# A change to a kernel

A Trainium2 kernel in raw Bass. Each change is traced through the code before it is run; then its result is given, and at the end why.

## The inputs

From the reference program:

~~~python
D_MODEL = 1024
BATCH = 1
SEQ = 512
DEPTH = 1
CHUNK = 64
GMLP_BLOCK = 128
GMLP_WIDTH = D_MODEL
GMLP_GROUPS = 8
GMLP_GROUP_DIM = GMLP_WIDTH // GMLP_GROUPS
MLSTM_HEADS = 4
MLSTM_HEAD_DIM = 256
MLSTM_WIDTH = MLSTM_HEADS * MLSTM_HEAD_DIM
CONV_K = 4
FFN_DIM = 4 * D_MODEL
EPS = 1e-6
OFF_U = 0
OFF_V = OFF_U + GMLP_WIDTH
OFF_Q = OFF_V + GMLP_WIDTH
OFF_K = OFF_Q + MLSTM_WIDTH
OFF_MV = OFF_K + MLSTM_WIDTH
OFF_O = OFF_MV + MLSTM_WIDTH
OFF_I = OFF_O + MLSTM_WIDTH
OFF_F = OFF_I + MLSTM_HEADS
OFF_GA = OFF_F + MLSTM_HEADS
OFF_GB = OFF_GA + D_MODEL
IN_COLS = OFF_GB + D_MODEL
_first_inputs = first_inputs
_narrow_inputs = first_inputs
DEPTH_2 = 2
HEAD_DIM = 64
A_HEADS = 4
DILATED_PATTERNS = ((128, 1), (512, 4), (2048, 16))
WIN_BLOCK = 64
B_HEADS = 8
MLA_Q_LORA = 384
MLA_KV_LORA = 256
MLA_NOPE = 64
MLA_ROPE = 32
MLA_V = 64
ROPE_THETA = 10000.0
C_HEADS = 4
DIFF_QK = 32
DIFF_V = 64
D_FF = 2816
QUERY_BLOCK = 128
NEG_INF = -1e30
def setup_inputs(seed=0):
    out = dict(first_inputs(seed))
    for name, value in second_inputs(seed + 1).items():
        if name != "x":
            out[name + "_2"] = value
    return out
def setup_inputs(seed=0):
    import zlib
    import numpy as np
    out = dict(_drawn_inputs(seed))
    spreads = {}
    factors = {'conv_b': 6.487,
     'ffn1_norm_2': 8.0,
     'mix_norm_2': 8.0,
     'mla_q_norm_2': 8.0,
     'mla_w_uq_2': 5.788,
     'mla_kv_norm_2': 8.0,
     'diff_lambda_q1_2': 8.0,
     'diff_lambda_k1_2': 8.0,
     'diff_lambda_q2_2': 8.0,
     'diff_lambda_k2_2': 8.0,
     'diff_head_norm_2': 41.789,
     'ffn2_norm_2': 8.0,
     'final_norm_2': 8.061}
    for name, (base, spread) in spreads.items():
        noise = np.random.default_rng([zlib.crc32(name.encode()), seed]).standard_normal(out[name].shape)
        drawn = base * np.exp(spread * noise) if base else spread * noise
        out[name] = __import__('jax').numpy.asarray(drawn.astype(out[name].dtype))
    for name, factor in factors.items():
        out[name] = (out[name] * factor).astype(out[name].dtype)
    return out
~~~

## The kernel

This version passes the check below. Parts that the changes do not touch are left out, as marked.

~~~python
import math
from contextlib import ExitStack
import numpy as np
import concourse.bass as bass
from concourse import mybir
F32 = mybir.dt.float32
I32 = mybir.dt.int32
ACT = mybir.ActivationFunctionType
ALU = mybir.AluOpType
AX_X = mybir.AxisListType.X
P = 128
S = 512
ST = S // P
D = 1024
# ... lines 15 to 76 left out
    for layer in range(LAYERS):
# ... lines 78 to 80 left out
    for name, layer, n, groups in phases:
# ... lines 82 to 156 left out
def turn_uses():
# ... lines 158 to 161 left out
    for layer in range(LAYERS):
        for n in range(ATT_STEPS + 7):
# ... lines 164 to 167 left out
            if pair_ending(n - 4) is not None:
                use((layer, "norm", pair_ending(n - 4)), "act")
# ... lines 170 to 179 left out
def build(nc: bass.Bass, A: dict, out: bass.AP):
    with ExitStack() as ctx:
# ... lines 182 to 184 left out
        def sem(name):
            if name not in names:
                names[name] = ctx.enter_context(nc.semaphore(name))
            return names[name]
        h = sb("h", [P, DT, S])
        xn = sb("xn", [P, DT, S])
        ring = sb("ring", [P, RING, SLOT_UNITS * UNIT])
        cols = sb("cols", [P, N_COLS])
        rs = sb("rs", [P, S])
        consts = sb("consts_sb", [P, N_CONSTS, P])
        stat = sb("stat", [P, 64])
        mod = sb("mod", [P, 48])
        arena = sb("arena", [P, 33792])
        ps = ctx.enter_context(nc.psum_tensor("ps", [P, 8, S], F32))
        ident, swap, ones = consts[:, IDENT, :], consts[:, SWAP, :], consts[:, ONES, :]
        def part(at, tiles, width=S):
            return arena[:, at:at + tiles * width].rearrange("p (t s) -> p t s", t=tiles)
        merged = part(0, 8)
        qf = part(4096, 8)
        kf = part(8192, 8)
        mv = part(12288, 4, D)
        so = part(16384, 8)
        tmp = part(20480, 4)
        first_sq = part(4096, 8)
        neg_m = part(22528, 4)
        e_mt = part(24576, 4)
        def cell_w(hd, j):
            at = (30720, 32000, 26624, 28672)[hd] + (0, 512, 896, 1152)[j]
            return arena[:, at:at + S - j * P]
        v_tok = part(4096, 4, D)
        first_v = part(8192, 2, 4 * S)
        gu = kf
        ws_t = part(12288, GROUPS, P)
        bs_row = part(13312, GROUPS, P)
        mix_base = part(14336, GROUPS, P)
        hid1 = part(0, FF_TILES)
        rows = arena[0:4, 26624:26624 + 8 * S].rearrange("p (t s) -> p t s", t=8)
        wif = arena[:, 0:DT * 36].rearrange("p (k m) -> p k m", k=DT)
        gate_b = sb("gate_b", [4, 2])
        gain_a = stat[:, 48:56]
        r_col = stat[:, 56:60]
        eps_col = stat[:, 0:1]
        c_row = arena[:, 15360:16384]
        gain1 = stat[:, 8:16]
        gain2 = stat[:, 16:24]
        x1_t = arena[:, 22528:26624].rearrange("p (j q s) -> p j q s", j=4, q=4)
        gate1 = arena[:, 32768:33536].rearrange("p (b s) -> p b s", b=3)
        a_col = stat[:, 24:40].rearrange("p (t h) -> p t h", t=ST)
        mv_mean = stat[:, 40:56].rearrange("p (t h) -> p t h", t=ST)
        ssq = sb("ssq", [P, S])
        nrm = sb("nrm", [P, 3, ST])
        bn = sb("bn", [P, ST, 2, 6])
        bn_mv = sb("bn_mv", [P, ST, 2])
        cell_rows = nc.dram_tensor("cell_rows", (HEADS, 2, S), F32, kind="Internal").ap()
        hid2 = part(0, F_TILES)
        hid_t = arena[:, 11264:19712].rearrange("p (j q s) -> p j q s", j=3, q=F_HALF)
        xn_t = arena[:, 19712:23808].rearrange("p (j q s) -> p j q s", j=4, q=4)
        rq = arena[:, 23808:24320]
        square_of = part(27392, 2)
        gate_w = arena[:, 26624:27392].rearrange("p (b s) -> p b s", b=3)
        gate_out = arena[:, 14336:15104].rearrange("p (b s) -> p b s", b=3)
        up_w = sb("up_w", [P, 1, S])
        hid1_t = arena[:, 16384:25600].rearrange("p (j q s) -> p j q s", j=3, q=12)
        xn1_t = [arena[:, at:at + 4 * HALF].rearrange("p (q s) -> p q s", q=4) for at in (25600, 27392, 28416)]
        sums = arena[:, 29696:33792].rearrange("p (c w) -> p c w", c=2)
        proj = part(0, 14)
        v_ac = part(7168, ST)
        v_b = part(9216, ST)
        q_b = part(11264, B_HEADS)
        k_b = part(15360, B_HEADS)
        probs = part(19456, 6)
        mixed = [proj[:, 10, :], proj[:, 11, :], proj[:, 12, :], arena[:, 26624:27136], proj[:, 7, :], proj[:, 8, :],
                 proj[:, 13, :], proj[:, 6, :]]
        qr = xn[:, 2:4, :]
        def prob(unit):
            return probs[:, unit % 8, :] if unit % 8 < 6 else qr[:, unit % 2, :]
        def bias_a(n):
            if n == 3:
                return proj[:, Q_IN:Q_IN + 2, :]
            at = (4, 6, 0)[WINDOW_AT[n]]
# ... lines 265 to 270 stand in the diff
        lam_in = sb("lam_in", [P, LAYERS, 4, 32])
        lam_w = sb("lam_w", [P, 32])
        lam_s = sb("lam_s", [P, 4])
        pos_i = arena[:, 28416:28416 + S + ST].bitcast(I32)
        probs_t = [arena[:, at:at + ST * S].rearrange("p (t s) -> p t s", t=ST) for at in (29696, 31744, 0, 22528)]
        minima = sb("minima", [P, 8])
        sums_p = sb("sums_p", [P, 2, 2, ST])
        inv_p = sb("inv_p", [P, 2, 2, ST])
        other = sb("other", [P, 2, 3, ST])
        def sums_of(chunk_number):
            if chunk_number >= FIRST_PAIRS:
                return sums[:, chunk_number % 2, :]
            at = ((16384, 18432) if chunk_number < 8 else (12288, 30720))[chunk_number % 2]
            return arena[:, at:at + 4 * S]
        def summed(chunk_number, product):
            if chunk_number < FIRST_PAIRS:
                return sem("pool_summed"), 4 * chunk_number + "dcbf".index(product) + 1
            return sem("summed"), chunk_number - FIRST_PAIRS + 1
        def gate_of(number):
            if SEVENS[number][0] == "out2":
                return gate_out
            return gate1 if number < FIRST_PAIRS else gate_w
        def out_t(j, q):
            at = 7168 + HALF * (3 * q + j) if 3 * q + j < 8 else 4608 if q == 2 else 11264 + HALF * j
            return arena[:, at:at + HALF]
        def chunk(name, c, it, per_it, layer):
            at = CHUNK_AT[name, it * per_it + c]
            return at % RING, at // RING + layer * (LAYER_CHUNKS // RING)
        def bank(name, t, it, per_it, layer):
            at = TILE_AT[name, it * per_it + t]
            return at % BANKS, at // BANKS + layer * (LAYER_TILES // BANKS)
        def wait(eng, name, value):
            if not (isinstance(value, int) and value <= 0):
                eng.wait_ge(sem(name), value)
        def wait_chunk(pe, name, c, it=0, per_it=0, layer=0):
            slot, before = chunk(name, c, it, per_it, layer)
            pe.wait_ge(sem(f"landed{slot}"), 16 * before + 16)
        def wait_bank(pe, name, t, it=0, per_it=0, layer=0):
            b, before = bank(name, t, it, per_it, layer)
            wait(pe, f"evacuated{b}", before)
        def wait_evacuated(eng, name, t, it=0, per_it=0, layer=0):
            b, before = bank(name, t, it, per_it, layer)
            eng.wait_ge(sem(f"evacuated{b}"), before + 1)
        def evacuated_count(name, t, layer=0):
            b, before = bank(name, t, 0, 0, layer)
            return sem(f"evacuated{b}"), before + 1
        def evacuated(name, t):
            return sem(f"evacuated{TILE_AT[name, t] % BANKS}")
        def bank_ap(name, t, layer=0):
            return ps[:, TILE_AT[name, t] % BANKS + (BANKS if name in ("mix", "uq", "turn", "uk", "uv") else 0), :]
        def joins(n):
            return sum(1 for m in range(n) if step(m)[0] == "C")
        def turn_bank(key):
            return ps[:, TURN_BANKS[TURN[key][0] % 3], :]
        def wait_turn_bank(pe, key):
            at = TURN[key][0]
            if at > 2:
                engine, n = TURN_READS[at - 3]
                pe.wait_ge(sem(f"turns_{engine}"), n + 1)
        def wait_turned(eng, key):
            eng.wait_ge(sem("turned"), TURN[key][0] + 1)
        def wait_turn_read(eng, key):
            _, engine, n = TURN[key]
            eng.wait_ge(sem(f"turns_{engine}"), n + 1)
        def last_turn(layer, j, u):
            return max((k for k in TURN if k[:2] == (layer, "turn") and k[3] == u and pair_of(k[2]) == j),
                       key=lambda k: TURN[k][0])
        def steps(eng, total, per_body, body, peel=0):
            full = total // per_body
            for it in range(full):
                body(it, range(per_body))
            if total % per_body:
                body(full, range(total % per_body))
        def wait_tile(eng, name, u, it=0, layer=0):
            K, upc, total, per = SHAPES[name]
            it, u = it + u // per, u % per
            unit = u * K + K - 1
            if (unit + 1) % upc == 0:
                slot, before = chunk(name, unit // upc, it, per * K // upc, layer)
                eng.wait_ge(sem(f"used{slot}"), before + 1)
# ... lines 351 to 354 left out
        def pe_product(pe, name, moving, layer=0, between=None):
# ... lines 356 to 375 left out
        def pe_token_product(pe, name, half, tile_base, layer=0, between=None):
# ... lines 377 to 391 left out
        def wait_token_tile(eng, name, half, st, layer=0, halves=2):
# ... lines 393 to 479 left out
        def _(pool):
# ... lines 481 to 513 left out
            for hd in range(HEADS):
                for which, places in enumerate((neg_m, e_mt)):
                    row = cell_rows[hd:hd + 1, which, :].to_broadcast([P, S])
# ... lines 517 to 532 left out
            def bias(layer, n):
# ... lines 534 to 536 left out
                every = dist[:, n % ST:n % ST + 1, :].to_broadcast([P, 2, S])
                nc.gpsimd.tensor_tensor(bias_a(n), bias_a(n), every, ALU.add).then_inc(sem("biases"), 1)
            pool.wait_ge(sem("xg"), DT)
            nc.gpsimd.dma_start(pos_i, A["pos"]).then_inc(sem("in_pos"), 16)
            for layer in range(LAYERS):
# ... lines 542 to 546 left out
                for hd in range(B_HEADS):
                    at = 32 if hd % 2 else 64
                    nc.gpsimd.dma_start(k_b[at:at + 32, hd, :], proj[at:at + 32, PE_IN, :]).then_inc(sem("k_placed"), 16)
# ... lines 550 to 569 left out
        def _(pe):
# ... lines 571 to 680 left out
            def spread_rows(st):
                if st == 1:
                    pe.wait_ge(sem("rows_ready"), 1)
                    pe.wait_ge(sem("pair_taken"), FIRST_PAIRS)
                    for i in range(ST):
                        mm = nc.tensor.matmul(ps[:, 7, i * HEADS:(i + 1) * HEADS], rows[:, 2, i * P:(i + 1) * P],
                                              ident[0:HEADS, 0:HEADS], start=True, stop=True)
# ... lines 688 to 812 left out
            def end_turn(place, blocks, done=True):
                half, st = place
                at = end_bank(half, st)
                for block in blocks:
                    u = END_TILES[half][block]
                    mm = nc.tensor.transpose(ps[:, at, block * P:(block + 1) * P], xn[:, u, st * P:(st + 1) * P], ident)
# ... lines 819 to 832 left out
            def end_last():
# ... lines 834 to 838 left out
                end_sums(square_of[:, 0, :])
                pe.wait_ge(sem("sq_made"), end_squares + 8)
                end_sums(square_of[:, 1, :], last=True).then_inc(sem("nrm_sum"), 1)
# ... lines 842 to 871 left out
            for layer in range(LAYERS):
                ffn("a", 3 * layer, layer)
                def turn_keys(bank0):
                    pe.wait_ge(sem("projected"), 14 * layer + PE_IN + 1)
                    nc.tensor.matmul(ps[:, bank0 + 3, :], swap, proj[:, PE_IN, :], start=True, stop=True)\
# ... lines 877 to 928 left out
                            elif final:
                                mm.then_inc(sem("first_tokens"), 1)
                token_pair(0)
                token_pair(1)
                pe.wait_ge(sem("pair_taken"), SEVEN_AT["in_v", layer, 0] + 1)
                pe.wait_ge(sem("q_normed"), Q_TILES * layer + Q_TILES)
                pe_product(pe, "uq", lambda k: proj[:, Q_IN + k, :], layer, turn_queries)
                pe.wait_ge(sem("kv_normed"), KV_TILES * layer + KV_TILES)
                wait_chunk(pe, "ukv", 0, layer=layer)
                slot = chunk("ukv", 0, 0, 0, layer)[0]
                for t in range(4):
                    wait_bank(pe, "uk", t, layer=layer)
                    for k in range(KV_TILES):
                        w = ring[:, slot, (t * KV_TILES + k) * UNIT:(t * KV_TILES + k + 1) * UNIT]
                        mm = nc.tensor.matmul(bank_ap("uk", t), w, proj[:, KV_IN + k, :], start=(k == 0),
                                              stop=(k == KV_TILES - 1))
                    mm.then_inc(sem("uk_tile"), 1)
                for t in range(ST):
                    wait_bank(pe, "uv", t, layer=layer)
                    for k in range(KV_TILES):
                        w = ring[:, slot, (8 + 4 * k) * UNIT:(12 + 4 * k) * UNIT]
                        mm = nc.tensor.matmul(bank_ap("uv", t), proj[:, KV_IN + k, t * P:(t + 1) * P], w,
                                              start=(k == 0), stop=(k == KV_TILES - 1))
                    mm.then_inc(sem("uv_tile" if t < ST - 1 else f"used{slot}"), 1)
                def scores(n):
                    kind, g, i = step(n)
                    if n == 0:
                        pe.wait_ge(sem("projected"), 14 * layer + 14)
                        wait_evacuated(pe, "turn", 1, layer=layer)
                        for t in range(ST):
                            wait_evacuated(pe, "uv", t, layer=layer)
                        pe.wait_ge(sem("v_scaled"), layer + 1)
                    if n > 1:
                        name = "exps" if step(n - 2)[0] == "B" else "minima"
                        pe.wait_ge(sem(name), UNITS_2 * layer + 2 * (n - 2) + 2)
                    if kind == "B" and i == 0 and g == 0:
                        pe.wait_ge(sem("zeros"), 4 * layer + 4)
                        pe.wait_ge(sem("k_placed"), 16 * B_HEADS * (layer + 1))
                        pe.wait_ge(sem("q_placed"), 16 * B_HEADS * (layer + 1))
                    qs = slice(i * P, (i + 1) * P)
                    for u in range(2):
                        if kind == "A":
                            r = slice(64 * u, 64 * u + 64)
                            q, k = proj[r, QA_IN + g, qs], proj[r, KA_IN + g, :]
                        elif kind == "C":
                            r = slice(64 * (g % 2) + 32 * u, 64 * (g % 2) + 32 * u + 32)
                            q, k = proj[r, QC_IN + g // 2, qs], proj[r, KC_IN + g // 2, :]
                        else:
                            q, k = q_b[:, 2 * g + u, qs], k_b[:, 2 * g + u, :]
                        mm = nc.tensor.matmul(ps[:, 2 * (n % 2) + u, :], q, k, start=True, stop=True)
                    mm.then_inc(sem("scores"), 1)
                def turn(n):
                    kind, _, i = step(n)
                    for u in ((i % 2,) if kind == "C" else (0, 1)):
                        unit = 2 * n if kind == "C" else 2 * n + u
                        if kind == "C":
                            pe.wait_ge(sem("joined"), 16 * layer + joins(n) + 1)
                        else:
                            pe.wait_ge(sem("exps"), UNITS_2 * layer + unit + 1)
                        wait_turn_bank(pe, (layer, "turn", n, u))
                        for kt in range(ST):
                            mm = nc.tensor.transpose(turn_bank((layer, "turn", n, u))[:, kt * P:(kt + 1) * P],
                                                     prob(unit)[:, kt * P:(kt + 1) * P], ident)
                        mm.then_inc(sem("turned"), 1)
                def weigh(j):
                    kind, g = PAIRS[j]
                    wait(pe, "mixed", 8 * layer + j)
                    for u in range(2):
                        wait_turn_read(pe, last_turn(layer, j, u))
                    for kt in range(ST):
                        for u in range(2):
                            if kind == "A":
                                v = v_ac[:, kt, 64 * (2 * g + u):64 * (2 * g + u) + 64]
                            elif kind == "C":
                                v = v_ac[:, kt, 256 + 64 * (g - 1 + u):256 + 64 * (g - 1 + u) + 64]
                            else:
                                v = v_b[:, kt, 64 * (2 * g + u):64 * (2 * g + u) + 64]
                            mm = nc.tensor.matmul(ps[64 * u:64 * u + 64, 6, :], v, probs_t[2 * (j % 2) + u][:, kt, :],
                                                  start=(kt == 0), stop=(kt == ST - 1))
                    mm.then_inc(sem("weighed"), 1)
# ... lines 1009 to 1018 stand in the diff
                    wait_turn_bank(pe, (layer, "head", c))
                    nc.tensor.matmul(turn_bank((layer, "head", c)), consts[:, HEAD_ONES, :], head_tmp[:, 0, :],
                                     start=True, stop=True).then_inc(sem("turned"), 1)
                for n in range(ATT_STEPS + 7):
                    if n < ATT_STEPS:
                        scores(n)
                    if 0 <= n - 3 < ATT_STEPS:
                        turn(n - 3)
                    if pair_ending(n - 4) is not None:
                        weigh(pair_ending(n - 4))
                    if head_pair(n - 7) is not None:
                        head_sums(head_pair(n - 7))
                for p in range(DOWN_PAIRS):
                    seven("out2", layer, p, UP_QUADS, out2_operand,
                          (lambda product, quad: (sem("out_sums"), 4 * layer + quad + 1)) if p == 0 else None,
                          "aefdcbg" if p == 0 else "aebdgcf", by_quads=p == 0)
                ffn("b", 3 * layer + 2, layer)
            end_last()
        @block.scalar
        def _(act):
            def take_first(number):
                act.wait_ge(sem("pair_a"), number + 1)
                wait(act, "pair_taken", number)
                nc.scalar.activation(gate_of(number)[:, 2, :], ps[:, 4 * half_of(number) + 3, 0:HALF], ACT.Copy)\
                    .then_inc(sem("first_taken"), 1)
            def first_pairs(name, places, function, used=None):
                n = dict(FIRST_PRODUCTS)[name]
                for p in range(n):
                    number = SEVEN_AT[name, 0, p]
                    take_first(number)
                    act.wait_ge(sem("pair_taken"), number + 1)
                    if used is not None:
                        wait(act, used, 2 * p - 2)
                    made = (gate1[:, 0:2, :].rearrange("p o s -> p (o s)"), up_w[:, 0, :])
                    for i in range(2):
                        nc.scalar.activation(places(2 * p + i), made[i], function).then_inc(sem("first_read"), 1)
            nc.scalar.preload_act_table(ACT.Silu)
            for t, engine in FIRST_SQUARES:
                if engine == "act":
                    act.wait_ge(sem(f"in_x{t // 4}"), 16)
                    nc.scalar.activation(first_sq[:, t, :], h[:, t, :], ACT.Square).then_inc(sem("first_sq_act"), 1)
            act.wait_ge(sem("in_c"), 16)
            nc.scalar.activation(c_row, c_row, ACT.Silu).then_inc(sem("c_act"), 1)
            nc.scalar.preload_act_table_set("natural_log_exp_and_others")
            act.wait_ge(sem("eps_set"), 1)
            act.wait_ge(sem("first_sum"), 1)
            nc.scalar.activation(rs[:, :], ps[:, 6, :], ACT.Ln, bias=eps_col, scale=1.0 / D)
            act.drain()
            nc.scalar.activation(rs[:, :], rs[:, :], ACT.Exp, scale=-0.5).then_inc(sem("first_root"), 1)
            for k in range(DT):
                act.wait_ge(sem("gain_col"), k + 1)
                act.wait_ge(sem("normed"), k + 1)
                nc.scalar.activation(xn[:, k, :], xn[:, k, :], ACT.Identity, bias=mod[:, k:k + 1],
                                     scale=gain1[:, k:k + 1]).then_inc(sem("xn1"), 1)
            def gelu_tiles(half):
                for st in range(ST):
                    t = ST * half + st
                    if t == ST - 1:
                        act.wait_ge(sem("v_first"), 1)
                    else:
                        wait_token_tile(act, "v", half, st)
                    nc.scalar.activation(v_tok[:, st, half * S:(half + 1) * S], bank_ap("v", t), ACT.Gelu_apprx_tanh)\
                        .then_inc(evacuated("v", t), 1)
            nc.scalar.preload_act_table(ACT.Gelu_apprx_tanh)
            gelu_tiles(0)
            nc.scalar.preload_act_table_set("natural_log_exp_and_others")
            act.wait_ge(sem("f_abs"), 1)
            nc.scalar.activation(rows[:, 2, :], rows[:, 2, :], ACT.Exp, scale=-1.0)
            act.drain()
            nc.scalar.activation(rows[:, 2, :], rows[:, 2, :], ACT.Ln, bias=1.0).then_inc(sem("f_log"), 1)
            act.wait_ge(sem("lam_dots"), 2 * LAYERS)
            nc.scalar.activation(lam_s[:, :], lam_s[:, :], ACT.Exp).then_inc(sem("lam_exp"), 1)
            act.wait_ge(sem("m_rows"), 1)
            nc.scalar.activation(rows[:, 5, :], rows[:, 5, :], ACT.Exp, scale=-1.0).then_inc(sem("rows_ready"), 1)
            gelu_tiles(1)
            act.wait_ge(sem("v_var"), 1)
            nc.scalar.activation(nrm[:, 2, :], nrm[:, 1, :], ACT.Sqrt).then_inc(sem("v_root"), 1)
            first_pairs("u", lambda t: gu[:, t, :], ACT.Gelu_apprx_tanh)
            first_pairs("ga", lambda t: tmp[:, t % 4, :], ACT.Sigmoid, "ga_used")
            first_pairs("o", lambda t: so[:, t, :], ACT.Sigmoid)
# ... lines 1099 to 1169 left out
            for p in range(DOWN_PAIRS):
# ... lines 1171 to 1177 left out
                for i, u in enumerate((p, p + 4)):
                    at = SQUARES["a", 0] + 4 * p + 2 * i
                    first, second = (xn[:, 3, :], xn[:, 7, :]) if p < 3 else (square_of[:, 0, :], square_of[:, 1, :])
# ... lines 1181 to 1197 left out
            def ffn(tag, layer, gain):
# ... lines 1199 to 1215 left out
                for p in range(DOWN_PAIRS):
                    take_first(SEVEN_AT["down_" + tag, layer, p])
                    base = SQUARES[("m", layer) if tag == "a" else ("a", layer + 1)]
                    if (tag, layer, p) == ("b", LAYERS - 1, DOWN_PAIRS - 1):
                        for i, u in enumerate((p + 4, p)):
                            act.wait_ge(sem("h_made"), DT * (at + 1) + 2 * p + i + 1)
                            act_square(act, base + 2 * p + i, square_of[:, i, :], h[:, u, :])
# ... lines 1223 to 1225 left out
                    for i, u in enumerate((p, p + 4)):
                        act_square(act, base + 2 * p + i, square_of[:, i, :], h[:, u, :])
# ... lines 1228 to 1230 left out
            for layer in range(LAYERS):
                ffn("a", layer, gain_of("mix", layer))
                def square_in(name, t):
                    act.wait_ge(sem("projected"), 14 * layer + t + 1)
                    q = SQUARES[name, layer] + t - (KV_IN if name == "kv" else Q_IN)
                    act_square(act, q, square_of[:, t % 2, :], proj[:, t, :])
# ... lines 1237 to 1276 left out
                def exps(n):
                    kind, g, i = step(n)
                    j = pair_of(n)
                    for u in range(2):
# ... lines 1281 to 1283 left out
                        if kind == "C":
                            total = sums_p[:, j % 2, g % 2, i:i + 1] if u == 0 else other[:, g % 2, 0, i:i + 1]
                        else:
                            total = sums_p[:, j % 2, u, i:i + 1]
# ... lines 1288 to 1290 left out
                def turned(n):
# ... lines 1292 to 1296 left out
                    nc.scalar.activation(dst, turn_bank((layer, "turn", n, 0)).rearrange("p (t s) -> p t s", t=ST), ACT.Copy)\
                        .then_inc(sem("turns_act"), 1)
                def spread(j):
                    wait_turned(act, (layer, "norm", j))
                    wait(act, "mixed", 8 * layer + j - 1)
                    nc.scalar.activation(spread_inv[:, j % 2, :], turn_bank((layer, "norm", j)), ACT.Copy)\
                        .then_inc(sem("turns_act"), 1)
# ... lines 1304 to 1306 left out
                def head_root(c):
                    wait_turned(act, (layer, "head", c))
                    nc.scalar.activation(head_tmp[:, 1, :], turn_bank((layer, "head", c)), ACT.Ln, bias=eps_col,
                                         scale=1.0 / 64).then_inc(sem("turns_act"), 1)
# ... lines 1311 to 1324 left out
                for p in range(DOWN_PAIRS):
# ... lines 1326 to 1328 left out
                    for i, u in enumerate((p, p + 4)):
                        act_square(act, SQUARES["b", layer] + 2 * p + i, square_of[:, i, :], h[:, u, :])
# ... lines 1331 to 1340 left out
        def _(dve):
# ... lines 1342 to 1371 left out
            def two(ap):
                return ap.rearrange("p (o s) -> p o s", o=1).to_broadcast([P, 2, HALF])
# ... lines 1374 to 1508 left out
            nc.vector.reciprocal(nrm[:, 1, :], nrm[:, 0, :]).then_inc(sem("v_var"), 1)
# ... lines 1510 to 1515 left out
            for g in range(GROUPS):
                dve.wait_ge(sem("mix_tile"), g + 1)
                base = mix_base[:, g:g + 1, :].to_broadcast([P, ST, P])
# ... lines 1519 to 1599 left out
            def cell_out(hd):
# ... lines 1601 to 1613 left out
                nc.vector.reciprocal(e_mt[:, hd, :], e_mt[:, hd, :]).then_inc(sem("cell_recip"), 1)
# ... lines 1615 to 1693 left out
            for p in range(DOWN_PAIRS):
# ... lines 1695 to 1711 left out
                for i in range(2):
                    at = SQUARES["a", 0] + 4 * p + 2 * i
                    first, second = (xn[:, 3, :], xn[:, 7, :]) if p < 3 else (square_of[:, 0, :], square_of[:, 1, :])
# ... lines 1715 to 1745 left out
            pos_r, turns = square_of[:, 0, :], square_of[:, 1, :]
# ... lines 1747 to 1793 left out
            def ffn(tag, layer, idx):
# ... lines 1795 to 1831 left out
                for p in range(DOWN_PAIRS):
# ... lines 1833 to 1848 left out
                    for i in range(2):
                        dve_add_square(dve, base + 2 * p + i, square_of[:, i, :])
            for layer in range(LAYERS):
# ... lines 1852 to 1859 left out
                def add_in(name, t):
                    q = SQUARES[name, layer] + t - (KV_IN if name == "kv" else Q_IN)
                    dve_add_square(dve, q, square_of[:, t % 2, :])
                for p in range(IN_PAIRS):
                    number = SEVEN_AT["in", layer, p]
                    if p == 0:
                        row("m")
                    elif p == 5:
                        rope(proj[:, PE_IN, :], 3 * layer + 1, 4 * half_of(number) + 3, square_of[:, 0, :])\
                            .then_inc(sem("roped"), 1)
                    take_pair_of_tiles(number)
                    next_sums(SEVEN_CHUNK_AT["in", layer, 0] + p + 2)
                    if p == 0:
                        wait_root("m")
                        for st in range(ST):
                            at = nc.vector.tensor_tensor_reduce(rq[:, 0:P], rs[:, st * P:(st + 1) * P], ident, 1.0, 0.0,
                                                                ALU.mult, ALU.add, r_col[:, st:st + 1])
                            dve.drain()
                    dve.drain()
                    for t, made in ((2 * p, first_tile()), (2 * p + 1, up_w[:, 0, :])):
                        by = {QC_IN: ("q_c", 0), QC_IN + 1: ("q_c", 1), QA_IN: ("q_a", 0), QA_IN + 1: ("q_a", 1)}.get(t)
                        by = cols[:, COL1[by[0]] + by[1]:COL1[by[0]] + by[1] + 1] if by is not None else 1.0
                        nc.vector.scalar_tensor_tensor(proj[:, t, :], made, by, rs[:, :], ALU.mult, ALU.mult)\
                            .then_inc(sem("projected"), 1)
                    dve.drain()
                    if p == 1:
                        for t in range(Q_TILES):
                            add_in("q", t)
                    elif p == 2:
                        row("q")
                        for t in range(KV_IN, KV_IN + KV_TILES):
                            add_in("kv", t)
                        wait_root("q")
                        for t in range(Q_TILES):
                            nc.vector.scalar_tensor_tensor(proj[:, Q_IN + t, :], proj[:, Q_IN + t, :], col("qn", t), rq,
                                                           ALU.mult, ALU.mult).then_inc(sem("q_normed"), 1)
                        dve.drain()
                    elif p == 3:
                        row("kv")
                        wait_root("kv")
                        for t in range(KV_TILES):
                            nc.vector.scalar_tensor_tensor(proj[:, KV_IN + t, :], proj[:, KV_IN + t, :], col("kvn", t), rq,
                                                           ALU.mult, ALU.mult).then_inc(sem("kv_normed"), 1)
                for t in range(2):
                    take_pair_of_tiles(SEVEN_AT["in_v", layer, t])
                    dve.drain()
                    for n in range(2):
                        for half, made in ((0, gate_w[:, n, :]), (1, up_w[:, 0, side(n)])):
                            last = nc.vector.tensor_scalar(v_ac[:, t + 2 * n, side(half)], made,
                                                           r_col[:, t + 2 * n:t + 2 * n + 1], None, ALU.mult)
                    if t:
                        last.then_inc(sem("v_scaled"), 1)
                    dve.drain()
                for t in range(2):
                    b = BANKS + bank("turn", t, 0, 0, layer)[0]
                    rope(qr[:, t, :], 3 * layer + 2 + t, b, square_of[:, t, :]).then_inc(evacuated("turn", t), 1)
                def least(n):
                    kind, g, i = step(n)
                    dve.wait_ge(sem("scores"), ATT_STEPS * layer + n + 1)
                    if n == 3:
                        dve.wait_ge(sem("q_placed"), 16 * B_HEADS * (layer + 1))
                    for u in range(2):
                        unit = 2 * n + u
                        src, out_min = ps[:, 2 * (n % 2) + u, :], minima[:, unit % 8:unit % 8 + 1]
                        if kind == "A":
                            a = A_STEPS.index(n)
                            dve.wait_ge(sem("biases"), 2 * ST * layer + a + 1)
                            last = nc.vector.tensor_tensor_reduce(prob(unit), src, bias_a(a)[:, u, :],
                                                                  SLOPES[2 * (2 * g + u)], 3.0e38, ALU.add, ALU.min, out_min)
                        elif kind == "C":
                            last = nc.vector.tensor_tensor_reduce(prob(unit), src, dist[:, i, :],
                                                                  SLOPES[2 * g + 1], 3.0e38, ALU.add, ALU.min, out_min)
                        else:
                            last = nc.vector.tensor_reduce(out_min, src, AX_X, ALU.max, negate=True)
                        last.then_inc(sem("minima"), 1)
                def join(n):
                    _, g, i = step(n)
                    dve.wait_ge(sem("exps"), UNITS_2 * layer + 2 * n + 2)
                    one = sums_p[:, pair_of(n) % 2, g % 2, i:i + 1]
                    total, inv, by = (other[:, g % 2, x, i:i + 1] for x in range(3))
                    nc.vector.reciprocal(inv, total)
                    dve.drain()
                    nc.vector.scalar_tensor_tensor(by, one, col("neg_lam"), inv, ALU.mult, ALU.mult)
                    dve.drain()
                    first, second = prob(2 * n), prob(2 * n + 1)
# ... lines 1945 to 1951 stand in the diff
                        return
                    wait_turned(dve, (layer, "turn", n, 1))
                    dst = probs_t[2 * (pair_of(n) % 2) + (g % 2 if kind == "C" else 1)][:, :, i * P:(i + 1) * P]
                    nc.vector.tensor_copy(dst, turn_bank((layer, "turn", n, 1)).rearrange("p (t s) -> p t s", t=ST))\
                        .then_inc(sem("turns_dve"), 1)
                def mix(j):
                    dve.wait_ge(sem("weighed"), 8 * layer + j + 1)
                    wait_turn_read(dve, (layer, "norm", j))
                    nc.vector.tensor_tensor(mixed[MIX_ORDER[j]], ps[:, 6, :], spread_inv[:, j % 2, :], ALU.mult)\
                        .then_inc(sem("mixed"), 1)
                def out_sums(q):
                    low, high = mixed[OUT_ROWS[q]], mixed[OUT_ROWS[q + 4]]
                    b11, b12, b21, b22 = (t[:, half:half + HALF] for t in (low, high) for half in (0, HALF))
                    t3, t2, t4 = (out_t(j, q) for j in range(3))
                    dve.drain()
                    nc.vector.tensor_tensor(t3, b22, b12, ALU.subtract)
                    dve.drain()
                    nc.vector.tensor_tensor(b12, b12, b11, ALU.subtract)
                    dve.drain()
                    nc.vector.tensor_tensor(t2, b22, b12, ALU.subtract)
                    dve.drain()
                    nc.vector.tensor_tensor(t4, b21, t2, ALU.subtract).then_inc(sem("out_sums"), 1)
                def head_norm(c):
                    dve.wait_ge(sem("head_root"), 2 * layer + c + 1)
                    nc.vector.scalar_tensor_tensor(mixed[6 + c], mixed[6 + c], col("head"),
                                                   head_tmp[:, 1, :], ALU.mult, ALU.mult).then_inc(sem("heads_normed"), 1)
                for n in range(ATT_STEPS + 9):
                    if n < ATT_STEPS:
                        least(n)
                    if 0 <= n - 1 < ATT_STEPS and step(n - 1)[0] == "C":
                        join(n - 1)
                    if pair_ending(n - 1) is not None:
                        invert(pair_ending(n - 1), n - 1)
                    if 0 <= n - 3 < ATT_STEPS:
                        turned(n - 3)
                    if pair_ending(n - 5) is not None:
                        mix(pair_ending(n - 5))
                    if head_pair(n - 9) is not None:
                        head_norm(head_pair(n - 9))
                    if n - ATT_STEPS in OUT_SUMS_AT:
                        out_sums(OUT_SUMS_AT.index(n - ATT_STEPS))
                    if n - ATT_STEPS in (3, 6):
                        next_sums(SEVEN_CHUNK_AT["out2", layer, (n - ATT_STEPS) // 3 - 1])
                dve.drain()
                out0 = SEVEN_CHUNK_AT["out2", layer, 0]
                for p in range(DOWN_PAIRS):
                    take_pair_of_tiles(SEVEN_AT["out2", layer, p])
                    dve.drain()
                    made = gate_out[:, 0:2, :].rearrange("p o s -> p (o s)")
                    nc.vector.tensor_tensor(h[:, p, :], h[:, p, :], made, ALU.add).then_inc(sem("h_mixed"), 1)
                    nc.vector.tensor_tensor(h[:, p + 4, :], h[:, p + 4, :], up_w[:, 0, :], ALU.add)\
                        .then_inc(sem("h_mixed"), 1)
                    if p < DOWN_PAIRS - 1:
                        next_sums(out0 + p + 2)
                    quad_sums(3 * layer + 2, p)
                    if p == DOWN_PAIRS - 1:
                        next_sums(out0 + p + 2)
                    for i in range(2):
                        dve_add_square(dve, SQUARES["b", layer] + 2 * p + i, square_of[:, i, :])
                ffn("b", layer, 3 * layer + 3)
            dve.wait_ge(sem("nrm_sum"), N_LAST + 1)
            nc.vector.tensor_scalar(nrm[:, 0, :], ps[:, end_bank(0, 3), 0:ST], 1.0 / D, EPS, ALU.mult, ALU.add)
            dve.drain()
            nc.vector.reciprocal(nrm[:, 1, :], nrm[:, 0, :]).then_inc(sem("nrm_recip"), 1)
            dve.wait_ge(sem("nrm_root"), N_LAST + 1)
            for n, (place, engine) in enumerate(END_BANKS):
                if engine == "dve":
                    dve.wait_ge(sem("end_turned"), n + 1)
                    nc.vector.tensor_scalar(end_row(*place), ps[:, end_bank(*place), :], nrm[:, 2, place[1]:place[1] + 1], None,
                                            ALU.mult).then_inc(sem("result_dve"), 1)
def columns(v):
    return np.ascontiguousarray(v.reshape(-1, P).T)
def units(w, order, upc):
    K = w.shape[0] // P
    w = w[:, order].reshape(K, P, -1, P).transpose(2, 0, 1, 3).reshape(-1, upc, P, P)
    return np.ascontiguousarray(w.transpose(0, 2, 1, 3).reshape(-1, P, upc * P))
def quads(w, pairs, groups):
    K = w.shape[0] // P
    t = w.reshape(K, P, -1, P).transpose(0, 2, 1, 3)
    chunks = np.zeros((len(pairs) * len(groups), P, 16 * P), np.float32)
# ... lines 2032 to 2038 left out
def lay_out(x):
# ... lines 2040 to 2043 left out
    every = np.arange(D)
# ... lines 2045 to 2047 left out
    A["w_u"] = quads(w_in[:, every], [(2 * p, 2 * p + 1) for p in range(4)], UP_QUADS)
    A["w_qk"] = quads(w_in[:, 2 * D + np.arange(2 * D)], [(2 * p, 2 * p + 1) for p in range(8)], UP_QUADS)
    A["w_mv"] = np.concatenate([wide(w_in[:, 4 * D + n * S:4 * D + (n + 1) * S]) for n in range(2)])
    A["w_o"] = quads(w_in[:, 5 * D + every], [(2 * p, 2 * p + 1) for p in range(4)], UP_QUADS)
    A["w_ga"] = quads(w_in[:, 6 * D + 8 + every], [(2 * p, 2 * p + 1) for p in range(4)], UP_QUADS)
    A["w_gb"] = quads(w_in[:, 7 * D + 8 + every], [(2 * p, 2 * p + 1) for p in range(4)], UP_QUADS)
# ... lines 2054 to 2058 left out
    A["w_out1"] = units(f["w_out"][0], every, 16)
# ... lines 2060 to 2065 left out
        for layer in range(LAYERS):
# ... lines 2067 to 2081 left out
    for layer in range(LAYERS):
# ... lines 2083 to 2105 left out
    for layer in range(LAYERS):
# ... lines 2107 to 2144 left out
~~~

## The check

Each version is built for the chip and then run in the instruction-level simulator with its race detector on. The run must end, and the outputs must be finite and agree with the reference within bounds. A version can fail by a data race, a semaphore race, a deadlock, NaN or inf, wrong values, a read of memory that it has not written, or a refusal by the build. The simulator fills memory that was never written with NaN and refuses most reads of bytes that still belong to an earlier tile.

## Change 1, to the kernel above

~~~diff
--- before.py
+++ after.py
@@ -265,6 +265,7 @@
             return xn[:, at:at + 2, :]
         head_tmp = xn[:, 4:6, :]
         spread_inv = proj[:, 4:6, :]
+        inv_wide = proj[:, 2:4, :]
         dist = part(24576, ST)
         cos_t = arena[:, 28672:29184]
         sin_t = arena[:, 29184:29696]
@@ -1009,10 +1010,8 @@
                     pe.wait_ge(sem("inverted"), 8 * layer + j + 1)
                     wait_turn_bank(pe, (layer, "norm", j))
                     for i in range(ST):
-                        for u in range(2):
-                            mm = nc.tensor.matmul(turn_bank((layer, "norm", j))[64 * u:64 * u + 64, i * P:(i + 1) * P],
-                                                  inv_p[:, j % 2, u, i:i + 1].to_broadcast([P, 64]), ident,
-                                                  start=True, stop=True)
+                        mm = nc.tensor.transpose(turn_bank((layer, "norm", j))[:, i * P:(i + 1) * P],
+                                                 inv_wide[:, j % 2, i * P:(i + 1) * P], ident)
                     mm.then_inc(sem("turned"), 1)
                 def head_sums(c):
                     pe.wait_ge(sem("head_sq"), 2 * layer + c + 1)
@@ -1945,7 +1944,11 @@
                     nc.vector.scalar_tensor_tensor(first, second, by, first, ALU.mult, ALU.add).then_inc(sem("joined"), 1)
                 def invert(j, n):
                     dve.wait_ge(sem("exps"), UNITS_2 * layer + 2 * n + 2)
-                    nc.vector.reciprocal(inv_p[:, j % 2, :, :], sums_p[:, j % 2, :, :]).then_inc(sem("inverted"), 1)
+                    nc.vector.reciprocal(inv_p[:, j % 2, :, :], sums_p[:, j % 2, :, :])
+                    dve.drain()
+                    every = inv_p[:, j % 2, :, :].rearrange("p u (i o) -> p i u o", o=1).to_broadcast([P, ST, 2, 64])
+                    wide_to = inv_wide[:, j % 2, :].rearrange("p (i u w) -> p i u w", i=ST, u=2)
+                    nc.vector.tensor_copy(wide_to, every).then_inc(sem("inverted"), 1)
                 def turned(n):
                     kind, g, i = step(n)
                     if kind == "C" and i % 2 == 0:
~~~

### Trace

1. Hunks in order.
 - Hunk 1 adds the name `inv_wide = proj[:, 2:4, :]`, a view of arena bytes and no new space.
 - Hunk 2, on PE, replaces eight broadcast matmuls from `inv_p` by four `nc.tensor.transpose` from `inv_wide[:, j % 2, ...]` into the `norm` turn bank. The semaphores `inverted` and `turned` are kept.
 - Hunk 3, on DVE, makes `invert` write `inv_p`, drain, then copy a broadcast of it into `inv_wide[:, j % 2, :]`. The increment of `inverted` moves to the copy.

2. Where does `inv_wide` lie? `proj = part(0, 14)` puts tile t at arena columns 512t to 512t+512. So `inv_wide` is columns 1024 to 2048: even j uses 1024:1536, odd j uses 1536:2048.

3. Is the new copy's shape legal? `inv_p[:, j % 2, :, :]` is [P, 2, ST]. It becomes [P, 4, 2, 1], broadcast to [P, 4, 2, 64]. The destination row of 512 splits as i=4, u=2, w=64, and 4·2·64 = 512. Both sides are SBUF fp32 on VectorE. The `dve.drain()` between the reciprocal and the copy covers the same-engine read-after-write, which the Trainium skill warns is otherwise stale. Nothing to object to here.

4. Is the transpose the same arithmetic? Block i has 128 columns, column 64u+w holding inverse (u, i) per query partition. Transposed, partition 64u+w and column i·128+p hold the inverse of query p. The old matmul of a [P, 64] broadcast against `ident` gave the same layout. The output is four 128-column fp32 blocks in one 2 KiB bank, each overwriting its own columns. The algebra holds, provided the source bytes stay intact.

5. Who else uses columns 1024:2048 during attention? First, the projected tiles 2 and 3. After p == 1 the code runs `add_in("q", t)` for all Q_TILES, so the query latents (384/128 = 3 tiles) lie within tiles 0 to 3. `pe_product(pe, "uq", ...)` and the `uk`/`uv` products consume the latents before `scores(0)`, which waits for the evacuation of `uv`. The exact value of `Q_IN` is not printed; with `Q_IN` 0, `bias_a(3)` takes tiles 0:2 and misses tiles 2:4. `spread_inv` is 4:6 and `mixed` names tiles 6, 7, 8, 10 to 13. None of these collides.

6. Does any arena view not named `proj` collide? Quoted: `probs_t = [arena[:, at:at + ST * S]... for at in (29696, 31744, 0, 22528)]`. ST·S = 2048, so `probs_t[2]` is arena columns 0:2048. Its kt slices are 0:512, 512:1024, 1024:1536 and 1536:2048. Therefore `inv_wide[:, 0, :]` is `probs_t[2][:, 2, :]` and `inv_wide[:, 1, :]` is `probs_t[2][:, 3, :]`, the same bytes.

7. When is `probs_t[2]` live? `weigh(j)` reads `probs_t[2 * (j % 2) + u][:, kt, :]`, so index 2 is every odd pair with u = 0. ACT's `turned(n)` writes `dst` from turn `(layer, "turn", n, 0)`. Its `dst` line is left out, but DVE's counterpart `probs_t[2 * (pair_of(n) % 2) + ...][:, :, i * P:(i + 1) * P]` and the read in `weigh` fix the indexing. Each write covers all four kt for one query block i.

8. Take an odd pair j = 1 ending at step e, assuming four consecutive steps i = 0..3 (the step order is left out). In DVE iteration n = e+1, `invert(1, e)` waits only for `exps` of step e, and writes 1536:2048. By then the copies of i = 0, 1 can already be in `probs_t[2]`, since `turned` runs three steps behind. Their kt = 3 slice is replaced by inverses. The copy of i = 3 comes later and writes columns 384:512 of that slice, over the inverses that `norm` has yet to read.

9. What does PE then read? In PE iteration e+4, `weigh(1)` multiplies with `probs_t[2][:, 3, :]`, now partly inverses, and afterwards the `norm` transposes read `inv_wide[:, 1, :]`, now partly probabilities. Both operands are wrong and finite, so the values are damaged on any schedule of that kind.

10. Is any pair of these accesses unordered? Take even j = 0 ending at e, with pair 1's first step at e+1. PE iteration e+4 issues `turn(e+1)` first, then `weigh(0)`, then the `norm` transposes reading 1024:1536. ACT's copy of step e+1, u = 0 waits for `turned` of that earlier transpose, which is already incremented before `norm`. It writes `probs_t[2][:, 2, 0:128]`, columns 1024:1152. The `norm` read waits for `inverted` and its turn bank, and neither says anything about this copy; the copy needs nothing from `norm`. So an ACT write and a PE read of the same bytes run unordered.

11. Could a hidden wait in ACT's `turned` (lines 1292 to 1296) close that? A guard for reusing `probs_t` would reasonably concern the pair two earlier, j - 2, whose buffer it is; it would not name the `norm` of pair j - 1. Those lines are left out. The printed code gives no such edge.

12. A second pair of accesses: `weigh(1)` at PE iteration e+4 reads `probs_t[2][:, 2, :]`, while `invert(2)` on DVE writes 1024:1536 after `exps` of pair 2's last step. With four steps that is step e+4, whose `scores` PE issues before `weigh(1)` in that iteration. DVE does wait for pair 0's `weighed` in `mix`, yet the printed code requires no wait for pair 1's before this copy. This too lacks an edge.

13. Weighing: the build has no visible ground for refusal, and all waits keep their increments, so no hang follows. The overlap of `inv_wide` with `probs_t[2]` damages values, and several of its accesses are unordered across ACT, PE and DVE. The race detector should meet the unordered pair during the attention steps, before the outputs are compared. The forecast is a data race, with wrong values as the runner-up.

Verdict before the run: it fails with a data race (chance of passing: 3 in 100).

### Result

The version failed with a data race.

~~~text
RaceCondition: Single-core race (core 0)
WRITE(arena) without proper synchronization with prior op READ(arena) which is PE instruction #3260, but this WRITE is only synchronized with PE instructions through #3247.
Prior Instruction I-5131 :  PE Matmult wait:S[turns_dve]>=4 out=[dt.float32@ps_set+2560:[[4096, 128], [1, 128]]] in=[dt.float32@consts_sb_set:[[640, 128], [1, 128]], dt.float32@arena_set+1024:[[33792, 128], [1, 128]]] start_tensor_calc=True stop_tensor_calc=True is_transpose=True tile_size=(128, 128) tile_position=(0, 0) 
Current Instruction I-11265 : ACT Activation wait:S[turned]>=9 out=[dt.float32@arena_set:[[33792, 128], [512, 4], [1, 128]]] in=[dt.float32@ps_set+3584:[[4096, 128], [1, 512]], 0, 1, 0] func=ActivationFunctionType.Copy  update:S[turns_act]++1
~~~

## Trying a fix

Step 10 found this pair: PE #3260 (I-5131) is the `norm` transpose reading `arena_set+1024`; ACT I-11265 writes `probs_t[2]`, and its `turned>=9` covers PE only through #3247. `inv_wide` needs 1024 columns unused during attention; `square_of`, columns 27392:28416, fits.

~~~diff
--- before.py
+++ after.py
@@ -266,5 +266,5 @@
         head_tmp = xn[:, 4:6, :]
         spread_inv = proj[:, 4:6, :]
-        inv_wide = proj[:, 2:4, :]
+        inv_wide = square_of
         dist = part(24576, ST)
         cos_t = arena[:, 28672:29184]
~~~

Columns 27392:28416 miss `dist`, all four `probs_t`, `mixed[3]`, `cos_t` and `sin_t`. The printed uses of `square_of` end with the query `rope` on DVE and resume after `h_mixed`. Slot reuse by pair j + 2 stays behind `mix(j)`, which waits for ACT's read of `norm`. No space is added. The remaining risk is a left-out line that uses `square_of` or `xn1_t` during attention, which seems small. Chance of passing: 89 in 100.

The patched version passed the check.

The run confirms that the race is gone and that the values agree; the patched version was not run on a chip. It cures the fault: the inverses share no bytes with `probs_t`, no wait is added, and the transposes stay. "resume after `h_mixed`" rests on left-out lines before `act_square`, and slot reuse behind `mix(j)` on the left-out step order. No second place shows in the printed code.

## Why change 1 failed

The rule, from the Trainium skill's overview: engines run independently, and only semaphores order their accesses to shared memory. Before the change `norm` read `inv_p`, a tensor of its own, so ACT's copies into `probs_t` needed no wait for it. A chip would be harmed: for odd pairs, `invert` and the probability copies both land before `weigh`, on overlapping bytes that `weigh` and then `norm` need (not run).

The trace in hindsight. Step 6 decided it by turning `probs_t[2]` into columns 0:2048, and step 10 named the very pair that the run reported. Step 12 is false: in the DVE iteration that runs `invert(2)`, `least` comes first and waits for `scores` of step e+5, which PE issues after `weigh(1)`, so that write is ordered after that read. Step 5's "None of these collides" covered only the views it listed, and step 6 added the one it lacked.

Step 8 assumed four steps per pair; `turned` >= 9 fits eight turns for the first pair, but does not prove four steps for pair 1. Steps 7 and 11 rested on left-out ACT lines; the message confirms the `dst` layout and that no hidden wait covers the read. The damage in steps 8 and 9 was not reported.

To carry over. When a change places a new buffer in a reused arena, turn every view of that arena live at the same time into column ranges, including those declared by raw offset rather than through the same name. For each overlap, find the wait (for two accesses of one engine, a wait or an explicit drain) that orders every two accesses of which at least one is a write, and check that no write lands on bytes whose old value is still needed.
